# A change to a kernel

A Trainium2 kernel in raw Bass. Each change is traced through the code before it is run; then its result is given, and at the end why.

## The inputs

From the reference program:

~~~python
D_MODEL = 1024
BATCH = 1
SEQ = 512
DEPTH = 2
N_MIXERS = 2
N_A_LAYERS = (DEPTH + 1) // 2
N_B_LAYERS = DEPTH // 2
GDN_HEADS = 8
GDN_DK = 128
GDN_DV = 128
GDN_CONV = 4
GDN_CHUNK = 64
GDN_HK = GDN_HEADS * GDN_DK
GDN_HV = GDN_HEADS * GDN_DV
GDN_IN = 2 * GDN_HK + 2 * GDN_HV + 2 * GDN_HEADS
GDN_CONV_CH = 2 * GDN_HK + GDN_HV
DSW_GROUPS = ((128, 1), (512, 4), (2048, 16))
DSW_N_GROUPS = len(DSW_GROUPS)
DSW_HEADS = 8
DSW_DH = 64
DSW_HG = DSW_HEADS * DSW_DH
DSW_IN = 3 * DSW_N_GROUPS * DSW_HG
REL_BUCKETS = 32
REL_MAX_DIST = 2048
REL_HEADS = DSW_N_GROUPS * DSW_HEADS
FFN_HIDDEN = -(-8 * D_MODEL // (3 * 256)) * 256
RMS_EPS = 1e-6
HEAD_DIM = 64
ROPE_THETA = 10000.0
NORM_EPS = 1e-6
NEG = -1e30
BRANCH_W = D_MODEL // 2
N_BRANCH = 4
NSA_HEADS = BRANCH_W // HEAD_DIM
NSA_KV = 2
NSA_R = NSA_HEADS // NSA_KV
CMP_LEN = 32
CMP_STRIDE = 16
CMP_HIDDEN = 256
SEL_LEN = 64
SEL_TOPK = 16
NSA_WINDOW = 512
SEL_Q_CHUNK = 32
FORCE_BONUS = 1e3
SWA_KV = 2
Q_BLOCK = 128
def setup_inputs(seed=0):
    out = dict(first_inputs(seed))
    for name, value in second_inputs(seed + 1).items():
        if name != "x":
            out[name + "_2"] = value
    return out
def setup_inputs(seed=0):
    import zlib
    import numpy as np
    out = dict(_drawn_inputs(seed))
    spreads = {}
    factors = {'norm_mix': 2.973,
     'gdn_out_norm': 4.472,
     'dsw_q_norm': 27.738,
     'dsw_k_norm': 21.986,
     'swa_sinks_2': 200.0,
     'conv_b_2': 200.0,
     'conv_ln_b_2': 200.0,
     'ffn_conv_b_2': 69.671,
     'norm_ffn': 6.61,
     'rel_bias': 3.225,
     'norm_mix_pre_2': 4.893,
     'norm_mix_post_2': 28.946,
     'norm_ffn_pre_2': 13.969,
     'norm_ffn_post_2': 28.574,
     'nsa_cmp_pos_2': 60.165,
     'conv_ln_g_2': 64.0,
     'pool_scale_2': 11.294,
     'nsa_cmp_w1_2': 2.726}
    for name, (base, spread) in spreads.items():
        noise = np.random.default_rng([zlib.crc32(name.encode()), seed]).standard_normal(out[name].shape)
        drawn = base * np.exp(spread * noise) if base else spread * noise
        out[name] = jnp.asarray(drawn.astype(out[name].dtype))
    for name, factor in factors.items():
        out[name] = (out[name] * factor).astype(out[name].dtype)
    return out
~~~

## The kernel

This version passes the check below. Parts that the changes do not touch are left out, as marked.

~~~python
import math
from contextlib import ExitStack, contextmanager
import numpy as np
import concourse.bass as bass
from concourse import mybir
from concourse.alu_op_type import AluOpType as ALU
F32 = mybir.dt.float32
ACT = mybir.ActivationFunctionType
LOG_AND_EXP, GELU, SILU = 6, 11, 18
NEG_TOP = -3.0e38
AX = mybir.AxisListType
ds = bass.ds
P = 128
S = 512
D = 1024
KT = D // P
# ... lines 17 to 20 left out
GH, GDK, GCONV, GC = 8, 128, 4, 128
# ... lines 22 to 24 left out
NCH = S // GC
# ... lines 26 to 56 left out
    near, far = row % HC, col[:, :HC]
# ... lines 58 to 104 left out
    def __init__(self, engine, sem, base=0):
        self.engine, self.sem, self.base, self.n = engine, sem, base, 0
# ... lines 107 to 112 left out
        self.nc, self.ins, self.out = nc, ins, out
# ... lines 114 to 124 left out
        self.slots = [sb(f"weight_slot{i}", [P, SLOT]) for i in range(2)]
# ... lines 126 to 137 left out
        self.ps = ctx.enter_context(nc.psum_tensor("psum", [P, 8, 512], F32))
# ... lines 139 to 149 left out
        bank, used = self.banks[self.turn], self.banks[1 - self.turn]
# ... lines 151 to 160 left out
def stream_weights(sp, c, steps, loads, loaded, done, first=0, ahead=0):
# ... lines 162 to 166 left out
def multiply_steps(pe, c, steps, dmas, loaded, done, freed, tiles, kt, weights, moving, ready=None, ready_from=0,
                   first=0, landed=0):
# ... lines 169 to 184 left out
def columns(w, n0, n):
    return w.rearrange("(k p) n -> p k n", p=P)[:, :, ds(n0, n)]
def set_up(c, ring, vec_rows, w_ab, scalars):
    nc, ins = c.nc, c.ins
# ... lines 189 to 202 left out
    for layer in range(DEPTH):
        pos = ins["nsa_cmp_pos_2"]
        vectors(f"cmp_pos{layer}", (pos[layer, 0, :, :], pos[layer, 1, :, :]))
    loads, at = [], 0
# ... lines 207 to 219 left out
    early = [x for x in loads if x[0] < 2]
# ... lines 221 to 333 left out
    def __init__(self, c, sems, rows=5, columns=7):
        self.c, self.rows, self.columns = c, rows, columns
        self.spaced, self.multiplied, self.kept, self.turned, self.biased = sems
        self.standing = c.slots[1][:, SLOT - 2 * self.WIDE * KT:SLOT].rearrange("p (k n) -> p k n", k=KT)
# ... lines 338 to 345 left out
    def load(self, engine, ring, n, half):
        ks = slice(half * (KT // 2), (half + 1) * (KT // 2))
        engine.dma_start(ring[self.place(n)][:, ks, :], columns(self.c.ins["w_ada"][0, :, :], n * 512, 512)[:, ks, :]
                         ).then_inc(self.c.ada_loaded[self.place(n)], 16)
    def multiply(self, pe, i, n, tile):
        c, nc = self.c, self.c.nc
        for k in range(KT):
            part = self.WIDE * (k % 4)
            last = nc.tensor.matmul(c.ps[part:part + self.WIDE, self.rows, :], self.standing[:, k, self.CENTRE - i:self.CENTRE - i + self.WIDE],
                                    tile[:, k, :], start=(i == 0 and k < 4), stop=(i == n - 1 and k >= KT - 4))
        last.then_inc(self.multiplied, 1)
# ... lines 357 to 379 left out
    def __init__(self, c, sems, diagonal, gain, shift=None, bank=0):
        self.c, self.diagonal, self.gain, self.shift, self.bank = c, diagonal, gain, shift, bank
        self.diagonal_ready, self.spread, self.scaled, self.ready = sems
    def scalar(self, act):
        c, nc = self.c, self.c.nc
        if self.shift is not None:
            for k in range(KT):
                act.wait_ge(self.scaled, k + 1)
                nc.scalar.activation(c.h[:, k, :], c.h[:, k, :], ACT.Identity, bias=self.shift(k)).then_inc(self.ready, 1)
# ... lines 389 to 401 left out
NORM_BANK, FFN_BANK, ENERGY_BANK, BUSY_BANK = 3, 7, 1, 2
# ... lines 403 to 408 left out
    def __init__(self, c, sems, square, total, bank):
        self.c, self.square, self.total, self.bank = c, square, total, bank
        self.squared, self.summed, self.spread, self.rooted = sems
    def square_tile(self, act, n, s, ap):
        act.wait_ge(self.summed, n + 1)
        self.c.nc.scalar.activation(self.square[:, s, :], ap, ACT.Square).then_inc(self.squared, 1)
# ... lines 415 to 433 left out
    def root(self, act):
        c, of = self.c, self.c.ps[:, self.bank, :]
        act.wait_ge(self.spread, 1)
        c.nc.scalar.activation(of, of, ACT.Ln, bias=c.eps[:, :], scale=1.0 / D).then_inc(self.rooted, 1)
        act.wait_ge(self.rooted, 1)
        c.nc.scalar.activation(of, of, ACT.Exp, scale=-0.5).then_inc(self.rooted, 1)
    def begin(self, dve):
        dve.sem_inc(self.summed, 1)
        self.c.nc.vector.memset(self.total[:, :], 0.0).then_inc(self.summed, 1)
    def add_tile(self, dve, n, s):
        dve.wait_ge(self.squared, n + 1)
        dve.wait_ge(self.summed, n + 2)
        self.c.nc.vector.tensor_tensor(self.total[:, :], self.total[:, :], self.square[:, s, :], ALU.add).then_inc(self.summed, 1)
# ... lines 447 to 450 left out
    def __init__(self, c, load, kt, moving, loaded, done, freed, **before):
        self.c, self.load, self.kt, self.moving = c, load, kt, moving
        self.loaded, self.done, self.freed, self.before = loaded, done, freed, before
        self.first = before.get("first", 0)
    @staticmethod
    def tile(slot, kt):
        return slot[:, SLOT - kt * P:SLOT].rearrange("p (k n) -> p k n", k=kt)
    def sync(self, sp, ahead=0):
        stream_weights(sp, self.c, KT, lambda n, slot: [(self.tile(slot, self.kt), self.load(n))],
            self.loaded, self.done, self.first, ahead)
# ... lines 461 to 464 left out
        def tile(n, s):
            dve.wait_ge(self.done, n + (self.first + 3))
            finish(n, self.c.ps[:, 4 * s, :]).then_inc(self.freed, 1)
# ... lines 468 to 474 left out
    def scalar(self, act, stats):
        load_table(self.c.nc, act, LOG_AND_EXP)
        for n in range(KT):
            act.wait_ge(self.freed, self.first + n + 3)
            stats.square_tile(act, n, n % 2, self.c.x[:, n, :])
        stats.root(act)
# ... lines 481 to 483 left out
        stats = RowStats(c, sems[4:8], square, total, FFN_BANK)
# ... lines 485 to 508 left out
class SevenProducts:
    BLOCKS = 4
    A11, A12, A21, A22, S1, S2, S4 = range(7)
    S3 = 2
    P1, P2, P6, P7, P4, P5, P3 = 0, 1, 2, 3, 4, 6, 7
    HALF = S // 2
    KH = FT // 2
    CHUNKS = ((0, 4), (4, 4), (8, 3))
    PAIRS = KT // 2
    first_copied = None
    WHOLE = 2
    def __init__(self, c, sems, hidden, sums_in, sums_hidden, work):
        self.c, self.hidden, self.sums_in, self.sums_hidden, self.work = c, hidden, sums_in, sums_hidden, work
        self.loaded = sems[0:2]
        self.before = 0
        self.folded, self.half_done, self.done, self.combined, self.t_in, self.t_hidden, self.multiplied, self.link = sems[2:10]
    def block(self, slot, b, kc=4):
        return slot[:, b * 512:b * 512 + kc * P]
    def operand(self, hidden, name, k):
        at = {"b11": 0, "b21": 0, "b22": 1, "t3": 1}
        if name in at:
            far = name in ("b21", "b22")
            of = self.hidden if hidden else self.c.h
            return of[:, k + far * (self.KH if hidden else KT // 2), at[name] * self.HALF:(at[name] + 1) * self.HALF]
        return (self.sums_hidden if hidden else self.sums_in)[:, ("t1", "t2", "t4").index(name), k, :]
    @staticmethod
    def tile_in(c, s, g):
        return c.slots[s][:, g * D:(g + 1) * D].rearrange("p (k n) -> p k n", k=KT)
    def sync(self, sp, load_in, load_out, ahead=False):
# ... lines 538 to 557 left out
    def gpsimd(self, pool, whole=False, lead=False):
        c, nc = self.c, self.c.nc
        def fold(s, kc, before):
# ... lines 561 to 586 left out
        c, nc, at = self.c, self.c.nc, slice(q * self.HALF, (q + 1) * self.HALF)
# ... lines 588 to 615 left out
    def begin(self, pe):
        pe.sem_inc(self.done, 2)
# ... lines 618 to 632 left out
        def products(s, bank, hidden, k0, kc, begin, end, folds, first=False):
# ... lines 634 to 672 left out
    def sum_input(self, dve, n, ready):
        h, nc, N = self.c.h, self.c.nc, KT // 2
        b11, b12 = h[:, 0:N, 0:self.HALF], h[:, 0:N, self.HALF:S]
        b21, b22 = h[:, N:KT, 0:self.HALF], h[:, N:KT, self.HALF:S]
        t1, t2, t4 = (self.sums_in[:, j, :, :] for j in range(3))
# ... lines 678 to 682 left out
    def sum_inputs_early(self, dve, ready):
        h, nc, N = self.c.h, self.c.nc, KT // 2
        b11, b12 = h[:, 0:N, 0:self.HALF], h[:, 0:N, self.HALF:S]
        b21, b22 = h[:, N:KT, 0:self.HALF], h[:, N:KT, self.HALF:S]
        t1, t2, t4 = (self.sums_in[:, j, :, :] for j in range(3))
# ... lines 688 to 693 left out
    def sum_inputs_late(self, dve, steps=WHOLE):
        h, nc, N = self.c.h, self.c.nc, KT // 2
        b12, b22 = h[:, 0:N, self.HALF:S], h[:, N:KT, self.HALF:S]
        dve.wait_ge(self.done, 2 + steps)
        nc.vector.tensor_tensor(b12, b22, b12, ALU.subtract).then_inc(self.t_in, 1)
    def whole_taken(self, dve):
        dve.sem_inc(self.combined, 4)
        dve.sem_inc(self.link, 4)
    def sum_hidden(self, dve, i):
        nc = self.c.nc
        near, far = self.hidden[:, ds(i, 1), :], self.hidden[:, ds(i + self.KH, 1), :]
        b11, b12 = near[:, :, 0:self.HALF], near[:, :, self.HALF:S]
        b21, b22 = far[:, :, 0:self.HALF], far[:, :, self.HALF:S]
        t1, t2, t4 = (self.sums_hidden[:, j, ds(i, 1), :] for j in range(3))
        dve.wait_ge(self.multiplied, i * 2 + (2 + self.before))
        nc.vector.tensor_tensor(t1, b12, b11, ALU.subtract).then_inc(self.t_hidden, 1)
        dve.wait_ge(self.t_hidden, i * 4 + 1)
        nc.vector.tensor_tensor(t2, b22, t1, ALU.subtract).then_inc(self.t_hidden, 1)
        nc.vector.tensor_tensor(b12, b22, b12, ALU.subtract).then_inc(self.t_hidden, 1)
        dve.wait_ge(self.t_hidden, i * 4 + 2)
        nc.vector.tensor_tensor(t4, b21, t2, ALU.subtract).then_inc(self.t_hidden, 1)
    def combine(self, dve, n, bank, half, full, c1, c2):
        c, nc = self.c, self.c.nc
        p = lambda r: c.ps[:, 4 * bank + r // 2, (r % 2) * self.HALF:(r % 2 + 1) * self.HALF]
        u2, u3, u4 = (self.work[:, j, :] for j in range(3))
        near, far = slice(0, self.HALF), slice(self.HALF, S)
        def put(to, at, x, y):
            nc.vector.tensor_tensor(to[..., at], x, y, ALU.add).then_inc(self.combined, 1)
        dve.wait_ge(self.half_done, half)
        if self.first_copied is None:
            nc.vector.tensor_copy(u4, p(self.P1)).then_inc(self.link, 1)
            dve.wait_ge(self.link, n * 4 + 1)
        else:
            dve.wait_ge(self.first_copied, n + 1)
            dve.sem_inc(self.link, 1)
        put(c1, near, u4, p(self.P2))
        nc.vector.tensor_tensor(u2, u4, p(self.P6), ALU.add).then_inc(self.link, 1)
        dve.wait_ge(self.link, n * 4 + 2)
        nc.vector.tensor_tensor(u3, u2, p(self.P7), ALU.add).then_inc(self.link, 1)
        dve.wait_ge(self.link, n * 4 + 3)
        put(c2, near, u3, p(self.P4))
        dve.wait_ge(self.done, full)
        nc.vector.tensor_tensor(u4, u2, p(self.P5), ALU.add).then_inc(self.link, 1)
        put(c2, far, u3, p(self.P5))
        dve.wait_ge(self.link, n * 4 + 4)
        put(c1, far, u4, p(self.P3))
    def combine_in(self, dve, i, s, c1, c2):
        self.combine(dve, i * 2 + s, s, i * 2 + (s + 1), i * 2 + (s + 3), c1, c2)
# ... lines 742 to 749 stand in the diff
class LayerAhead:
    HALVES = 2 * ADA_FIRST
    def __init__(self, c, ctx, layer, tile, scratch):
        sb = lambda name, shape: ctx.enter_context(c.nc.sbuf_tensor(name, shape, F32))
        self.c, self.layer, self.scratch = c, layer, scratch
        self.tile = tile.rearrange("p (h k) n -> p h k n", h=2)
        self.scaled = sb("tile_rows", [P, ADA_FIRST, S])
        self.table = sb("bias_table", [BUCKETS + 1, WG * WH])
        self.rows = sb("bias_rows_here", [WH, 4, 256])
# ... lines 759 to 764 left out
    def load_table(self, act):
        c = self.c
        act.dma_start(self.table[0:BUCKETS, :], c.ins["rel_bias"]).then_inc(self.table_loaded, 16)
        act.dma_start(self.hot[:, :, :], c.const("buckets", BUCKETS + 1).rearrange("b (g n) -> b g n", g=4)).then_inc(self.table_loaded, 16)
# ... lines 769 to 798 left out
        for at in (2 * part, 2 * part + 1):
# ... lines 800 to 819 left out
        at, b = 4 * ADA_TILES * self.layer, c.column("b_ada") + 4 * ADA_TILES * self.layer
# ... lines 821 to 824 left out
def swiglu(c, layer, ahead=None):
    nc = c.nc
    w_in, w_out = c.ins["w_ffn_in"][layer, :, :], c.ins["w_ffn_out"][layer, :, :]
    with c.nc.sbuf_tensor(f"ffn_hidden{layer}", [P, FT, S], F32) as hidden:
        with c.stage(gate=[P, 2, S], up=[P, 2, S], total=[P, S], square=[P, 2, S], sums_in=[P, 3, KT // 2, S // 2],
                     sums_hidden=[P, 3, FT // 2, S // 2], work=[P, 3, S // 2]) as (
                block, sems, gate, up, total, square, sums_in, sums_hidden, work):
            gated, added, energy_done, energy_kept = sems[10:12] + sems[20:22]
# ... lines 833 to 836 left out
            stats = RowStats(c, sems[16:20], square, total, NORM_BANK)
# ... lines 838 to 957 left out
class DecayRows:
    G, E, B = range(3)
    AB, COLS, VECS = 4, 4, (7, 6)
    def __init__(self, c, sems, st, ring, vec_rows, decay_rows, decay_cols, w_ab, scalars):
# ... lines 962 to 968 left out
        self.work, self.stacked, self.row = st["qk"][0:GH, 1:5, :], st["qk"][:, 5, :], st["qk"][:, 6, :]
# ... lines 970 to 982 left out
    def load(self, sp, i):
        for half in range(2):
            self.ada.load(sp, self.ring, ADA_FIRST + i, half)
    def modulate(self, pe, i):
        n = ADA_FIRST + i
        at = Modulation.place(n)
# ... lines 989 to 999 left out
        work, stacked, decay_rows, scalars = self.work, self.stacked, self.decay_rows, self.scalars
        link = Links(act, self.links[0])
# ... lines 1002 to 1027 left out
        work, decay_rows, scalars = self.work, self.decay_rows, self.scalars
        link = Links(dve, self.links[1])
# ... lines 1030 to 1050 left out
    def finish(self, dve):
        c, nc = self.c, self.c.nc
        self.ada.add_bias(dve, ADA_FIRST, ADA_ROWS)
        dve.wait_ge(self.turned, 1)
        nc.vector.tensor_copy(self.decay_cols[:, :, :].rearrange("p t (q h) -> p t q h", h=GH),
                              c.ps[:, self.COLS, :].rearrange("p (t q n) -> p t q n", t=TT, q=4)[:, :, :, 0:GH])
class HeadProducts(SevenProducts):
    def __init__(self, c, sems):
        self.c = c
        self.loaded = sems[0:2]
        self.folded, self.half_done, self.done, self.combined, self.t_in, self.link = sems[2:8]
        self.sums_in = c.x[:, 0:6, :].rearrange("p a s -> p (a s)").rearrange("p (j k n) -> p j k n", j=3, k=KT // 2)
        self.work = c.x[:, 6:8, :].rearrange("p a s -> p (a s)").rearrange("p (j n) -> p j n", j=4)
    def sync(self, sp):
        with sp.Fori(0, GH - 1) as i:
            for pair in range(2):
                sp.wait_ge(self.done, i * 2 + (pair + 1))
                pair_weights(self.c, sp, i + 1, pair, self.loaded[pair])
    def fold(self, pool, n, pair):
        nc, b, at = self.c.nc, lambda j: self.block(self.c.slots[pair], j), n * 8 + 4 * pair
# ... lines 1071 to 1078 left out
        for pair in range(2):
# ... lines 1080 to 1085 left out
    def multiply(self, pe, n, pair, which, first=False):
        c, nc, at = self.c, self.c.nc, n * 8 + 4 * pair
        OPERANDS = {self.P1: (self.A11, "b11"), self.P2: (self.A12, "b21"), self.P6: (self.S2, "t2"), self.P7: (self.S3, "t3"),
                    self.P4: (self.A22, "t4"), self.P5: (self.S1, "t1"), self.P3: (self.S4, "b22")}
# ... lines 1090 to 1112 left out
    def product(self, r):
        return self.c.ps[:, r // 2, (r % 2) * self.HALF:(r % 2 + 1) * self.HALF]
# ... lines 1115 to 1117 left out
        nc, p, at, step = self.c.nc, self.product, n * 8 + 4 * pair, n * 2 + pair
        u2, u3, u4 = (self.work[:, j, :] for j in range(3))
        near = slice(0, self.HALF)
# ... lines 1121 to 1130 left out
        nc, p, at, step = self.c.nc, self.product, n * 8 + 4 * pair, n * 2 + pair
        u2, u3, u4 = (self.work[:, j, :] for j in range(3))
        far = slice(self.HALF, S)
# ... lines 1134 to 1138 left out
def gdn_heads(c, st, ring, vec_rows, decay_rows, decay_cols, w_ab, scalars):
    nc = c.nc
    G, E, B = range(3)
    with c.stage(two_qkv=[P, 2, 3, S], picks=[BETA_ROWS.stop, 2, P], hot=[BETA_ROWS.stop, GH], chunkmask=[P, P]) as (
            block, sems, two_qkv, picks, hot, chunkmask):
        rows = DecayRows(c, sems[31:55], st, ring, vec_rows, decay_rows, decay_cols, w_ab, scalars)
        root = vec_rows.rearrange("p t n -> p (t n)").rearrange("p (a s) -> p a s", a=2)
# ... lines 1146 to 1152 left out
        (P1, P2, P6, P7, P4, P5, P3) = (seven.P1, seven.P2, seven.P6, seven.P7, seven.P4, seven.P5, seven.P3)
# ... lines 1154 to 1238 left out
        def _(act):
# ... lines 1240 to 1251 left out
            def begin(n, s):
# ... lines 1253 to 1291 left out
        def _(dve):
            cw = c.column("gdn_conv")
            dve.sem_inc(freed, 2)
            def convolve(n, s, tiles):
# ... lines 1296 to 1298 left out
                for t in tiles:
                    dve.wait_ge(filtered, n * 3 + t + 1)
                    for back in range(1, GCONV):
                        ins = nc.vector.scalar_tensor_tensor(
# ... lines 1303 to 1309 left out
            def head(n, s, follow):
# ... lines 1311 to 1339 left out
                    nc.vector.tensor_scalar(st["kbg"][:, ds(n, 1), at], c.ps[:, 5, at], decay_cols[:, t, ds(n + 2 * GH, 1)], None, ALU.mult)
# ... lines 1341 to 1344 left out
                    nc.vector.tensor_scalar(st["vb"][:, ds(n, 1), at], c.ps[:, 6, at], decay_cols[:, t, ds(n + 1 * GH, 1)], None, ALU.mult)
# ... lines 1346 to 1352 left out
                near, far = (st["lt"][half, ds(n, 1), :].rearrange("p a (t n) -> p (a t) n", t=TT) for half in (slice(HC, P), slice(0, HC)))
                nc.vector.tensor_tensor(near, made[0:HC, :, :], decay[0:HC, :, :], ALU.mult)
                nc.vector.tensor_tensor(far[:, :, 0:HC], made[HC:P, :, HC:P], decay[HC:P, :, HC:P], ALU.mult).then_inc(freed, 1)
# ... lines 1356 to 1370 left out
            rows.finish(dve)
            seven.combine_early(dve, 0, 1, raw[2], z(0))
            seven.combine_late(dve, 0, 1, raw[2], z(0))
            with dve.Fori(0, GH // 2 - 1) as i:
                head(i * 2, 0, True)
# ... lines 1376 to 1381 stand in the diff
    nw, og = st["lt"], st["qd"]
    with c.stage(levels=[P, LEVELS, HC], masked=[P, 2, S], pairs=[P, 2, S], inner=[P, 2, S], scaled=[P, ADA_LATE, S],
                 stats=[P, 3, GH]) as (block, sems, levels, masked, pairs, inner, scaled, stats):
        normed, tile = scaled[:, 0:2, :], c.slots[1][:, :].rearrange("p (a k n) -> p a k n", a=2, k=KT // 2)
        (mask_ready, pair_ready, started, turned, x_done, x_copied, yz_done, cleared, tu_ready,
         w_done, w_copied, v_done, v_copied, o_done, squared, summed, rooted, inverted, norm_ready, o_turned, gated,
         s_done, s_ready, widened) = sems[:24]
# ... lines 1389 to 1396 stand in the diff
        square = pairs
        LAST = LEVELS - 2
        BLOCKS = (slice(0, HC), slice(HC, P))
        CROSSED = ((BLOCKS[0], BLOCKS[1]), (BLOCKS[1], BLOCKS[0]))
        W = TT * HC
        CHUNKS = [slice(t * HC, (t + 1) * HC) for t in range(TT)]
# ... lines 1403 to 1412 left out
        def _(sp):
            sp.dma_start(levels[:, :, :], c.const("levels").rearrange("p (l n) -> p l n", l=LEVELS)).then_inc(consts, 16)
            sp.dma_start(c.x[:, :, :], c.kept).then_inc(x_back, 16)
            for j in range(ADA_LATE):
                for half in range(2):
                    if j:
                        sp.wait_ge(taken, 2 * (j - 1) + half + 1)
                    sp.dma_start(tile[:, half, :, :], columns(c.ins["w_ada"][0, :, :], (ADA_FIRST + ADA_ROWS + j) * 512, 512)
                                 [:, half * (KT // 2):(half + 1) * (KT // 2), :]).then_inc(half_loaded[half], 16)
# ... lines 1422 to 1430 stand in the diff
                if h >= 4:
                    pool.wait_ge(turned, h - 3)
                nc.gpsimd.tensor_tensor(tiles(pair_of[h % 4]), lower[:, h, :, 0:HC],
# ... lines 1434 to 1440 left out
            pool.sem_inc(next_cleared, 1)
# ... lines 1442 to 1454 left out
            for k in range(KT):
# ... lines 1456 to 1461 left out
                    pool.wait_ge(pool_link, 2 * k)
                    nc.gpsimd.tensor_tensor(to, to, row, ALU.add).then_inc(pool_link, 1)
                if at == KT // 2 - 1:
# ... lines 1465 to 1473 stand in the diff
                if h >= 2:
                    pe.wait_ge(t_begun, h)
# ... lines 1476 to 1523 left out
                    last = nc.tensor.matmul(c.ps[:, 6 + h % 2, at], st["kbg"][:, h, at], uu[:, h, at], start=True, stop=True)
# ... lines 1525 to 1559 left out
                    last = nc.tensor.matmul(to, uu[:, h, at], st["vb"][:, h, at], start=True, stop=(n == 0))
# ... lines 1561 to 1577 left out
            def updates(n, f):
                at = slice(n * P, (n + 1) * P)
# ... lines 1580 to 1584 left out
            def turn_out(n, f):
                pe.wait_ge(norm_ready, 2 * n + f + 1)
                if n:
                    pe.wait_ge(gated, 2 * n - 1 + f)
                else:
                    pe.wait_ge(w_copied, GH)
                for j in range(HALF):
                    last = nc.tensor.transpose(c.ps[:, 6 + f, j * P:(j + 1) * P], normed[:, f, j * P:(j + 1) * P], c.ident[:, :])
                last.then_inc(o_turned, 1)
            pe.wait_ge(w_copied, GH)
# ... lines 1595 to 1600 stand in the diff
                    values(n, 1)
                    if n == 0:
                        sum_tiles()
# ... lines 1604 to 1606 left out
                if n < NCH - 1:
                    updates(n, 0)
                if n < NCH:
# ... lines 1610 to 1625 stand in the diff
        def _(act):
            def start(h):
                act.wait_ge(turned, h + 1)
                nc.scalar.activation(tu[:, h, :, :], c.ps[:, 4:6, 0:W] if h == 1 else c.ps[:, 6:8, 0:W], ACT.Copy).then_inc(t_begun, 1)
            def copy_inner(i, h):
                j, at = i * GH + h, slice(0, P) if i < LAST else BLOCKS[1]
# ... lines 1632 to 1642 left out
            for h in range(GH + 2):
# ... lines 1644 to 1651 left out
                if h >= 2:
                    act.wait_ge(w_done, h - 1)
                    nc.scalar.activation(nw[:, h - 2, P:S], c.ps[:, 6 + h % 2, P:S], ACT.Copy, scale=-1.0).then_inc(w_copied, 1)
# ... lines 1655 to 1665 left out
            def roots(n, f):
# ... lines 1667 to 1669 left out
                hs = slice(f * HALF, (f + 1) * HALF)
                nc.scalar.activation(stats[:, 1, hs], stats[:, 0, hs], ACT.Sqrt, bias=c.eps[:, :], scale=1.0 / P).then_inc(rooted, 1)
            for n in range(NCH):
                copy_values(n, 0)
                copy_values(n, 1)
                for f in range(2):
                    squares(n, f)
                    roots(n, f)
# ... lines 1678 to 1684 stand in the diff
                nc.vector.tensor_tensor(first, levels[:, LEVELS - 1:LEVELS, :].to_broadcast([P, TT, HC]),
                                        first, ALU.subtract).then_inc(started, 1)
            def level(i, h):
# ... lines 1688 to 1694 left out
            def scale_row(i, k):
# ... lines 1696 to 1704 left out
                if at == KT // 2 - 1:
                    dve.wait_ge(ada_link, i * KT + (k + 1))
                    dve.sem_inc(taken, 1)
# ... lines 1708 to 1736 left out
            def normalise(n, f):
                hs = slice(f * HALF, (f + 1) * HALF)
# ... lines 1739 to 1741 left out
                nc.vector.tensor_reduce(stats[:, 0, hs], square[:, f, :].rearrange("p (h d) -> p h d", d=P), AX.X, ALU.add
                                        ).then_inc(summed, 1)
                dve.wait_ge(rooted, 2 * n + f + 1)
                nc.vector.reciprocal(stats[:, 2, hs], stats[:, 1, hs]).then_inc(inverted, 1)
# ... lines 1746 to 1748 left out
                nc.vector.tensor_tensor(normed[:, f, :].rearrange("p (h d) -> p h d", d=P),
                                        c.ps[:, 2 + f, :].rearrange("p (h d) -> p h d", d=P),
                                        stats[:, 2, hs].unsqueeze(2).to_broadcast([P, HALF, P]), ALU.mult).then_inc(norm_ready, 1)
            def gate(n, f):
                hs, at = slice(f * HALF, (f + 1) * HALF), slice(n * P, (n + 1) * P)
                gain = c.column("gdn_out_norm")
                dve.wait_ge(o_turned, 2 * n + f + 1)
                nc.vector.scalar_tensor_tensor(og[:, hs, at], c.ps[:, 6 + f, :].rearrange("p (h d) -> p h d", d=P),
                                               c.vec[:, gain:gain + 1], st["z"][:, hs, at], ALU.mult, ALU.mult).then_inc(gated, 1)
            for n in range(NCH + 1):
# ... lines 1759 to 1761 left out
                for f in range(2):
                    if n < NCH - 1:
# ... lines 1764 to 1769 stand in the diff
    nc = c.nc
    with ExitStack() as ctx:
        sb = lambda name, shape: ctx.enter_context(nc.sbuf_tensor(name, shape, F32))
        st = {"z": sb("silu_z", [P, GH, S]), "qd": sb("q_decayed", [P, GH, S]), "qk": sb("qk_decayed", [P, GH, S]),
              "lt": sb("l_transposed", [P, GH, S]), "kbg": sb("keys_beta_decay", [P, GH, S]),
              "kd": sb("keys_to_end", [P, GH, S]), "vb": sb("values_beta", [P, GH, S]),
              "ends": sb("decay_of_chunks", [P, GH, NCH])}
        ring = [st[name][:, :, :] for name in ("z", "qd", "qk", "lt", "kbg", "kd", "vb")]
        with (nc.sbuf_tensor("decay_rows", [BETA_ROWS.stop, 3, S], F32) as rows, nc.sbuf_tensor("decay_cols", [P, TT, 4 * GH], F32) as cols,
              nc.sbuf_tensor("vector_rows", [P, 8, P], F32) as vec_rows, nc.sbuf_tensor("decay_scalars", [GH, 4], F32) as scalars):
# ... lines 1780 to 1782 left out
        gdn_core(c, layer, st, c.slots[0][:, :].rearrange("p (h a n) -> p h a n", h=GH, a=2), c.h[:, :, :])
def load_table(nc, act, table):
    act.add_instruction(mybir.InstLoadActFuncSet(name=nc.get_next_instruction_name(), act_func_set_id=table, engine=act.engine))
# ... lines 1786 to 1789 left out
def window_part(c, engine, m, part, loaded):
    g, n, w = m // (WH // 2), m % (WH // 2), c.ins["dsw_w_in"][0, :, :]
    engine.dma_start(c.slots[m % 2][:, part * D:(part + 1) * D].rearrange("p (k n) -> p k n", k=KT),
                     columns(w, n * P + (part * WG + g) * WHG, P)).then_inc(loaded, 16)
class WindowProducts(SevenProducts):
    S1, S2, S3, S4 = 6, 7, 2, 0
    PLACE = {0: (1, 0), 1: (1, 1), 2: (0, 0), 3: (0, 1), 4: (1, 0), 6: (1, 1), 7: (0, 0)}
    def __init__(self, c, sems, h_of, work, raw):
        self.c, self.h_of, self.work, self.raw = c, h_of, work, raw
        (self.first_done, self.half_done, self.late_done, self.done, self.combined, self.t_in, self.t_late, self.link,
         self.folded) = sems
        self.sums_in = c.x[:, :, :].rearrange("p a s -> p (a s)").rearrange("p (j k n) -> p j k n", j=4, k=KT // 2)
    def sum_group(self, engine, of, g, done):
        h, N = self.h_of[g], KT // 2
        b11, b12 = h[:, 0:N, 0:self.HALF], h[:, 0:N, self.HALF:S]
        b21, b22 = h[:, N:KT, 0:self.HALF], h[:, N:KT, self.HALF:S]
        t1, t2, t3, t4 = (self.sums_in[:, j, :, :] for j in range(4))
        at = 4 * max(g - 1, 0)
        of.tensor_tensor(t1, b12, b11, ALU.subtract).then_inc(done, 1)
        engine.wait_ge(done, at + 1)
        of.tensor_tensor(t2, b22, t1, ALU.subtract).then_inc(done, 1)
        of.tensor_tensor(t3, b22, b12, ALU.subtract).then_inc(done, 1)
# ... lines 1812 to 1814 left out
        nc, b, at = self.c.nc, lambda j: self.block(self.c.slots[m % 2], j), 4 * (m - 1)
# ... lines 1816 to 1820 left out
        nc, b, at = self.c.nc, lambda j: self.block(self.c.slots[m % 2], j), 4 * (m - 1)
# ... lines 1822 to 1824 left out
    def product(self, r):
        bank, half = self.PLACE[r]
        return self.c.ps[:, bank, half * self.HALF:(half + 1) * self.HALF]
    def moving(self, m, name, k):
        if name[0] == "t":
            return self.sums_in[:, int(name[1]) - 1, k, :]
        far, half = name in ("b21", "b22"), name == "b22"
        return self.h_of[m // (WH // 2)][:, k + far * (KT // 2), half * self.HALF:(half + 1) * self.HALF]
    def multiply(self, pe, m, which):
        c, nc, at, g = self.c, self.c.nc, 4 * (m - 1), m // (WH // 2)
        OPERANDS = {self.P1: (self.A11, "b11"), self.P2: (self.A12, "b21"), self.P6: (self.S2, "t2"), self.P7: (self.S3, "t3"),
                    self.P4: (self.A22, "t4"), self.P5: (self.S1, "t1"), self.P3: (self.S4, "b22")}
        for r in which:
# ... lines 1838 to 1844 left out
            if r in (self.P6, self.P7, self.P4):
                sums = {self.P6: 2, self.P7: 3, self.P4: 4}[r]
# ... lines 1847 to 1855 left out
    def combine_early(self, dve, m, kept):
        nc, p, at = self.c.nc, self.product, 4 * (m - 1)
        u2, u3, u4 = (self.work[:, j, :] for j in range(3))
# ... lines 1859 to 1866 left out
    def combine_late(self, dve, m):
        nc, p, at = self.c.nc, self.product, 4 * (m - 1)
        u2, u3, u4 = (self.work[:, j, :] for j in range(3))
# ... lines 1870 to 1883 left out
def window_attention(c, layer, scratch, biases, o_groups, neg_max, sums, tile):
# ... lines 1885 to 1887 left out
    with c.stage(square=[P, 2, S], root=[P, 2, 8], key_root=[P, S], q_two=[P, 2, S], k_two=[P, 2, S], v_rows=[P, 2, TT, P],
# ... lines 1889 to 1902 left out
        (P1, P2, P6, P7, P4, P5, P3) = (seven.P1, seven.P2, seven.P6, seven.P7, seven.P4, seven.P5, seven.P3)
# ... lines 1904 to 2176 left out
        def _(dve):
# ... lines 2178 to 2203 left out
            def scale_part(r):
# ... lines 2205 to 2211 left out
                for k in range(2 * b, 2 * b + 2):
# ... lines 2213 to 2217 left out
                    ins = nc.vector.scalar_tensor_tensor(to, row, col, to, ALU.mult, ALU.add).then_inc(ada_link, 1)
# ... lines 2219 to 2370 left out
def dilated_attention(c, layer, ahead, scratch):
    nc = c.nc
    with ExitStack() as ctx:
        sb = lambda name, shape: ctx.enter_context(nc.sbuf_tensor(name, shape, F32))
# ... lines 2375 to 2420 left out
    def __init__(self, c, sems, sums_in, work, raw):
        self.c, self.sums_in, self.work, self.raw = c, sums_in, work, raw
        self.first_done, self.half_done, self.combined, self.h_summed, self.link, self.folded = sems
# ... lines 2424 to 2445 left out
    def product(self, r):
        return self.c.ps[:, self.BANKS[r // 2], (r % 2) * self.HALF:(r % 2 + 1) * self.HALF]
# ... lines 2448 to 2551 left out
            def load(g, j):
                sp.wait_ge(projected, g * 4 + (j + 1))
                attend_step(c, sp, layer, g, j, STEPS[j], HALVES, WIDE, loaded[j % 2])
# ... lines 2555 to 2992 left out
    def __init__(self, c, sems, loaded, done, sums_in, work):
        self.c, self.loaded, self.done, self.sums_in, self.work = c, loaded, done, sums_in, work
        self.folded, self.half_done, self.combined, self.t_in, self.link = sems
# ... lines 2996 to 3122 left out
            def tile(s, t):
                return c.slots[s][:, t * D:(t + 1) * D].rearrange("p (k n) -> p k n", k=KT)
# ... lines 3125 to 3266 left out
    def __init__(self, c, sems, out, gain, square, total, diagonal, next_norm=True):
        self.next_norm = next_norm
        self.c, self.out, self.gain, self.square, self.total, self.diagonal = c, out, gain, square, total, diagonal
        (self.kept, self.squared, self.crossed, self.summed, self.turned, self.rooted, self.inverted, self.diagonal_ready, self.spread,
         self.scaled, self.pool_added, self.link, self.next_ready, self.late_squared, self.z_summed) = sems
        self.kinds = slice(0, 3 if next_norm else 1)
# ... lines 3273 to 3334 left out
    def begin(self, dve):
        dve.sem_inc(self.summed, 1)
        self.c.nc.vector.memset(self.total[:, self.kinds, :], 0.0).then_inc(self.summed, 1)
# ... lines 3338 to 3403 left out
    def __init__(self, c, sems, q, room, gain):
        self.c, self.q, self.gain = c, q, gain
        self.total, self.late, self.diagonal, self.next_diagonal = room
        (self.turned, self.rooted, self.inverted, self.diagonal_ready, self.spread, self.scaled, self.added, self.link,
         self.z_summed, self.next_ready, self.next_spread, self.ready) = sems
        self.tokens, self.columns = slice(q * self.HS, (q + 1) * self.HS), slice(q * self.TQ, (q + 1) * self.TQ)
# ... lines 3410 to 3435 left out
    def root(self, act):
        c = self.c
        act.wait_ge(self.turned, 1)
        c.nc.scalar.activation(self.small(0), c.ps[:, self.Y_BANK, 0:self.TQ], ACT.Sqrt, bias=c.eps[:, :], scale=1.0 / D).then_inc(self.rooted, 1)
# ... lines 3440 to 3488 left out
    def __init__(self, c, sems, room, post, gain):
        HalfTail.__init__(self, c, sems[3:], 1, room, gain)
        self.post = post
        self.late_squared, self.late_kept, self.late_done = sems[0:3]
# ... lines 3493 to 3534 left out
    def __init__(self, c, sems, operands, work):
        self.c, self.operands, self.work = c, operands, work
        self.loaded = (sems[LOAD0], sems[LOAD1]) + tuple(sems[30:32])
        self.folded, self.half_done, self.done, self.combined, self.link, self.first_done, self.first_copied = sems[32:39]
        self.summed = sems[39:43]
# ... lines 3540 to 3543 left out
    def block(self, n, j):
        return self.buffer(n)[:, j * self.KB:(j + 1) * self.KB]
# ... lines 3546 to 3578 left out
    def operand(self, b, name, k):
        b11, t3, b21, b22 = self.quarters(b)
        at = {"b11": b11, "t3": t3, "b21": b21, "b22": b22}
        if name in at:
            return at[name][:, k, :]
        return self.operands[b][1][:, ("t1", "t2", "t4").index(name), k, :]
# ... lines 3585 to 3810 left out
        def combine(i, m):
            ffn.combine_out(dve, i, m, c.h[:, ds(i * 2 + m, 1), :], c.h[:, ds(i * 2 + (m + ffn.PAIRS), 1), :])
# ... lines 3813 to 3827 left out
    def __init__(self, c, sems, out, gain, square, total, diagonal, rows):
        AddNormedPairs.__init__(self, c, sems, out, gain, square, total, diagonal, False)
        self.rows = rows
        self.x_turned, self.x_copied, self.z_turned, self.made, self.stored = (
            self.diagonal_ready, self.spread, self.scaled, self.pool_added, self.next_ready)
# ... lines 3833 to 4030 left out
~~~

## The check

Each version is built for the chip and then run in the instruction-level simulator with its race detector on. The run must end, and the outputs must be finite and agree with the reference within bounds. A version can fail by a data race, a semaphore race, a deadlock, NaN or inf, wrong values, a read of memory that it has not written, or a refusal by the build. The simulator fills memory that was never written with NaN and refuses most reads of bytes that still belong to an earlier tile. The race detector takes semaphore waits and drains, with what follows from them, as order. Queue order serves between TensorE's matmuls and transposes, except in the row-tile case below; on another engine it does not order a compute instruction's write after an earlier compute instruction's read, whatever the distance. It also counts as data races, when nothing orders them, two engines on one PSUM bank and 32-partition quadrant, reads included; two matmuls from different row tiles of one tiling mode into one bank and quadrant; and two Pool instructions in which different Q7 cores both read or both write the same 16 partitions, the cores being counted from each operand's start partition. A wait on an engine's compute instruction covers its earlier compute instructions. Most reads of SBUF or PSUM bytes last written under another tensor's name are refused, padding included.

## Change 1, to the kernel above

~~~diff
--- before.py
+++ after.py
@@ -742,8 +742,8 @@
     def combine_out(self, dve, i, m, c1, c2):
         self.combine(dve, i * 2 + (m + FT), m, i * 2 + (m + FT + 1), i * 6 + (3 * m + FT + 5), c1, c2)
 COPIES = 16
-def first_ffn_weights(c, sp, layer):
-    for s in range(2):
+def first_ffn_weights(c, sp, layer, steps=range(2)):
+    for s in steps:
         for g in range(2):
             sp.dma_start(SevenProducts.tile_in(c, s, g), columns(c.ins["w_ffn_in"][layer, :, :], s * (FT // 2) * P + g * F1, P)
                          ).then_inc(c.next_sems()[(LOAD0, LOAD1)[s]], 16)
@@ -1376,6 +1376,110 @@
                 head(i * 2 + 1, 1, True)
             head(GH - 2, 0, True)
             head(GH - 1, 1, False)
+class CoreOut(SevenProducts):
+    def __init__(self, c, sems, o, sums, work, tiles):
+        self.c, self.o, self.work, self.tiles = c, o, work, tiles
+        self.sums_in = sums.rearrange("p (j k n) -> p j k n", j=3, k=KT // 2)
+        self.loaded = sems[0:2]
+        self.folded, self.half_done, self.fifth_done, self.done, self.combined, self.t_in, self.link, self.finished = sems[2:10]
+    def load(self, sp, pair):
+        for g in range(2):
+            sp.dma_start(self.tile_in(self.c, pair % 2, g), columns(self.c.ins["gdn_w_out"][0, :, :], (2 * pair + 1 - g) * P, P)
+                         ).then_inc(self.loaded[pair % 2], 16)
+    def operand(self, hidden, name, k):
+        at = {"b11": 0, "b21": 0, "b22": 1, "t3": 1}
+        if name in at:
+            return self.o[:, k + (name in ("b21", "b22")) * (KT // 2), at[name] * self.HALF:(at[name] + 1) * self.HALF]
+        return self.sums_in[:, ("t1", "t2", "t4").index(name), k, :]
+    def fold(self, pool, pair):
+        nc, b, at = self.c.nc, lambda j: self.block(self.c.slots[pair % 2], j), 4 * pair
+        pool.wait_ge(self.loaded[pair % 2], 32 * (pair // 2 + 1))
+        nc.gpsimd.tensor_tensor(b(self.S1), b(self.A21), b(self.A22), ALU.add).then_inc(self.folded, 1)
+        pool.wait_ge(self.folded, at + 1)
+        nc.gpsimd.tensor_tensor(b(self.S2), b(self.S1), b(self.A11), ALU.subtract).then_inc(self.folded, 1)
+        nc.gpsimd.tensor_tensor(b(self.SUM3), b(self.A11), b(self.A21), ALU.subtract).then_inc(self.folded, 1)
+        pool.wait_ge(self.folded, at + 2)
+        nc.gpsimd.tensor_tensor(b(self.SUM4), b(self.A12), b(self.S2), ALU.subtract).then_inc(self.folded, 1)
+    SUM3, SUM4 = 6, 7
+    def product(self, pair, r):
+        r = self.P1 if r == self.P3 else r
+        return self.c.ps[:, 4 * (1 - pair % 2) + r // 2, (r % 2) * self.HALF:(r % 2 + 1) * self.HALF]
+    def multiply(self, pe, pair, which):
+        c, nc = self.c, self.c.nc
+        OPERANDS = {self.P1: (self.A11, "b11"), self.P2: (self.A12, "b21"), self.P6: (self.S2, "t2"), self.P7: (self.SUM3, "t3"),
+                    self.P4: (self.A22, "t4"), self.P5: (self.S1, "t1"), self.P3: (self.SUM4, "b22")}
+        for r in which:
+            b, name = OPERANDS[r]
+            if r == self.P1:
+                pe.wait_ge(self.loaded[pair % 2], 32 * (pair // 2 + 1))
+                if pair >= 2:
+                    pe.wait_ge(self.combined, 4 * (pair - 1))
+            if r in (self.P6, self.P7, self.P3):
+                pe.wait_ge(self.folded, 4 * pair + {self.P6: 2, self.P7: 3, self.P3: 4}[r])
+            if r in (self.P6, self.P7, self.P4):
+                pe.wait_ge(self.t_in, {self.P6: 2, self.P7: 3, self.P4: 4}[r])
+            if r == self.P3:
+                pe.wait_ge(self.combined, 4 * pair + 1)
+            for k in range(KT // 2):
+                last = nc.tensor.matmul(self.product(pair, r), self.block(c.slots[pair % 2], b)[:, k * P:(k + 1) * P],
+                                        self.operand(False, name, k), start=(k == 0), stop=(k == KT // 2 - 1))
+            if r == self.P4:
+                last.then_inc(self.half_done, 1)
+            if r == self.P5:
+                last.then_inc(self.fifth_done, 1)
+            if r == self.P3:
+                last.then_inc(self.done, 1)
+    def sum_o(self, dve):
+        o, nc, N = self.o, self.c.nc, KT // 2
+        b11, b12 = o[:, 0:N, 0:self.HALF], o[:, 0:N, self.HALF:S]
+        b21, b22 = o[:, N:KT, 0:self.HALF], o[:, N:KT, self.HALF:S]
+        t1, t2, t4 = (self.sums_in[:, j, :, :] for j in range(3))
+        nc.vector.tensor_tensor(t1, b12, b11, ALU.subtract).then_inc(self.t_in, 1)
+        dve.wait_ge(self.t_in, 1)
+        nc.vector.tensor_tensor(t2, b22, t1, ALU.subtract).then_inc(self.t_in, 1)
+        nc.vector.tensor_tensor(b12, b22, b12, ALU.subtract).then_inc(self.t_in, 1)
+        dve.wait_ge(self.t_in, 2)
+        nc.vector.tensor_tensor(t4, b21, t2, ALU.subtract).then_inc(self.t_in, 1)
+    def combine(self, dve, pair, finish, early):
+        nc, at, p = self.c.nc, 4 * pair, lambda r: self.product(pair, r)
+        u2, u3, u4, u1 = (self.work[:, j, :] for j in range(4))
+        c1, c2 = (self.tiles[:, 2 * (pair % 2) + j, :] for j in range(2))
+        near, far = slice(0, self.HALF), slice(self.HALF, S)
+        if early:
+            dve.wait_ge(self.half_done, pair + 1)
+            nc.vector.tensor_copy(u1, p(self.P1)).then_inc(self.link, 1)
+            dve.wait_ge(self.link, at + 1)
+            nc.vector.tensor_tensor(c1[:, near], u1, p(self.P2), ALU.add).then_inc(self.combined, 1)
+            nc.vector.tensor_tensor(u2, u1, p(self.P6), ALU.add).then_inc(self.link, 1)
+            dve.wait_ge(self.link, at + 2)
+            nc.vector.tensor_tensor(u3, u2, p(self.P7), ALU.add).then_inc(self.link, 1)
+            dve.wait_ge(self.link, at + 3)
+            nc.vector.tensor_tensor(c2[:, near], u3, p(self.P4), ALU.add).then_inc(self.combined, 1)
+            return
+        dve.wait_ge(self.fifth_done, pair + 1)
+        nc.vector.tensor_tensor(c2[:, far], u3, p(self.P5), ALU.add).then_inc(self.combined, 1)
+        nc.vector.tensor_tensor(u4, u2, p(self.P5), ALU.add).then_inc(self.link, 1)
+        dve.wait_ge(self.combined, 4 * pair + 3)
+        finish(2 * pair, c2).then_inc(self.finished, 1)
+        dve.wait_ge(self.done, pair + 1)
+        dve.wait_ge(self.link, at + 4)
+        nc.vector.tensor_tensor(c1[:, far], u4, p(self.P3), ALU.add).then_inc(self.combined, 1)
+        dve.wait_ge(self.combined, 4 * pair + 4)
+        finish(2 * pair + 1, c1).then_inc(self.finished, 1)
+    def vector(self, dve, finish, stats):
+        stats.begin(dve)
+        for pair in range(self.PAIRS):
+            self.combine(dve, pair, finish, True)
+            if pair:
+                for s in range(2):
+                    stats.add_tile(dve, 2 * pair - 2 + s, s)
+            self.combine(dve, pair, finish, False)
+    def scalar(self, act, stats):
+        load_table(self.c.nc, act, LOG_AND_EXP)
+        for n in range(KT):
+            act.wait_ge(self.finished, n + 1)
+            stats.square_tile(act, n, n % 2, self.c.x[:, n, :])
+        stats.root(act)
 def gdn_core(c, layer, st, tu, uu):
     nc = c.nc
     HALF = GH // 2
@@ -1389,8 +1493,9 @@
         consts, t_begun = sems[28:30]
         x_back, pool_link = sems[41:43]
         half_loaded, (taken, ada_link, ada_summed, ada_biased, next_cleared) = sems[34:36], sems[36:41]
-        out = ProjectOut(c, lambda n: columns(c.ins["gdn_w_out"][0, :, :], n * P, P), GH, lambda k: og[:, k, :],
-                         sems[24:26], sems[26], sems[27])
+        out_room = st["kbg"].rearrange("p h s -> p (h s)")
+        out = CoreOut(c, sems[44:54], og, out_room[:, 0:3 * D], out_room[:, 3 * D:4 * D].rearrange("p (j n) -> p j n", j=4),
+                      st["vb"])
         stats_of_x = RowStats(c, sems[30:34], pairs, normed[:, 0, :], FFN_BANK)
         state = masked[:, :, :].rearrange("p a (h d) -> p (a h) d", d=P)
         v_new = inner[:, :, :].rearrange("p a (h d) -> p (a h) d", d=P)
@@ -1422,9 +1527,15 @@
             sp.wait_ge(taken, 2 * ADA_LATE)
             sp.wait_ge(yz_done, (LAST + 1) * GH)
             sp.wait_ge(widened, GH)
+            for pair in range(2):
+                out.load(sp, pair)
+            for pair in range(2):
+                sp.wait_ge(out.done, pair + 1)
+                out.load(sp, 2 + pair)
             sp.wait_ge(next_cleared, 1)
-            first_ffn_weights(c, sp, layer)
-            out.sync(sp)
+            for step in range(2):
+                sp.wait_ge(out.done, 3 + step)
+                first_ffn_weights(c, sp, layer, (step,))
         @block.gpsimd
         def _(pool):
             def pair(h):
@@ -1465,9 +1576,12 @@
                     pool.wait_ge(pool_link, 2 * k + 1)
                     pool.wait_ge(taken, 2 * POOL_ROW + half)
                     pool.sem_inc(taken, 1)
+            for n in range(out.PAIRS):
+                if n >= 2:
+                    pool.wait_ge(out.done, n - 1)
+                out.fold(pool, n)
         @block.tensor
         def _(pe):
-            pe.sem_inc(out.done, 2)
             keep_busy(c, pe, 0, CORE_BUSY)
             def turn(h):
                 pe.wait_ge(started, h + 1)
@@ -1595,6 +1709,9 @@
             for n in range(NCH + 1):
                 if n < NCH:
                     values(n, 0)
+                if n == NCH:
+                    pe.wait_ge(gated, 4)
+                    out.multiply(pe, 0, (out.P1, out.P2))
                 if n:
                     turn_out(n - 1, 0)
                 if n < NCH:
@@ -1610,16 +1727,11 @@
                     outputs(n, 1)
                 if n < NCH - 1:
                     updates(n, 1)
-            with pe.Fori(0, KT // 2) as i:
-                for s in range(2):
-                    pe.wait_ge(out.loaded[s], i * 16 + 16)
-                    pe.wait_ge(out.freed, i * 2 + (s + 1))
-                    for k in range(GH):
-                        if s == 0 and k % HALF == 0:
-                            pe.wait_ge(gated, 2 * NCH - 1 + k // HALF)
-                        last = nc.tensor.matmul(c.ps[:, 4 * s, :], out.tile(c.slots[s], GH)[:, k, :], og[:, k, :],
-                                                start=(k == 0), stop=(k == GH - 1))
-                    last.then_inc(out.done, 1)
+            out.multiply(pe, 1, (out.P1, out.P2))
+            for n in range(2):
+                out.multiply(pe, n, (out.P6, out.P7, out.P4, out.P5, out.P3))
+            for n in range(2, out.PAIRS):
+                out.multiply(pe, n, (out.P1, out.P2, out.P6, out.P7, out.P4, out.P5, out.P3))
             stats_of_x.tensor(pe)
             keep_busy(c, pe, 2, 2)
         @block.scalar
@@ -1678,7 +1790,6 @@
             out.scalar(act, stats_of_x)
         @block.vector
         def _(dve):
-            dve.sem_inc(out.freed, 2)
             def start(h):
                 dve.wait_ge(pair_ready, h + 1)
                 first = tiles(pair_of[h % 4])
@@ -1764,6 +1875,9 @@
                         advance(n, f)
                     if n < NCH:
                         normalise(n, f)
+            dve.wait_ge(w_copied, GH)
+            dve.wait_ge(gated, 2 * NCH)
+            out.sum_o(dve)
             dve.wait_ge(x_back, 16)
             out.vector(dve, add_gated(c, layer, 2), stats_of_x)
 def gated_deltanet(c, layer):
~~~

### Trace

1. Hunks in order.
- `first_ffn_weights` gains `steps`, default `range(2)`.
- New class `CoreOut`: seven products over `gdn_w_out`, slots 0 and 1, PSUM banks 0-7, ten semaphores.
- In `gdn_core`, `out` becomes `CoreOut(c, sems[44:54], og, ...)`, with sums and work in `st["kbg"]` and result tiles in `st["vb"]`.
- SP: four pair loads, then FFN weights one step at a time.
- Pool: four folds.
- PE: `out.done` seed removed, pair 0's P1/P2 moved to n == NCH, the rest after the loop.
- DVE: `freed` seed removed, `sum_o` added.

2. Semaphores. `sems[44:54]` gives `loaded` 44-45 and eight names on 46-53. Printed users of this stage stop at 42 (`sems[41:43]`). `DecayRows` takes `sems[31:55]`, so indices this high appear to exist. The old seeds of 2 belonged to `out.done` and `out.freed`; all new counts start at zero: `half_done >= pair+1`, `done >= pair+1`, `finished >= n+1`. No wait still expects the seed.

3. Shapes. `kbg` holds 8*512 = 4096 columns. Sums take 3072 = 3*4*256 and work takes 1024 = 4*256. Blocks 0-7 at 512 columns fill 4096. Slot 1 is also viewed as 2*4*512 = 4096, so SLOT holds them. All operands of Pool are SBUF.

4. Algebra. `load` puts column tile 2p+1 at g=0 (A11, A12) and tile 2p at g=1 (A21, A22). S1=A21+A22, S2=S1-A11, SUM3=A11-A21, SUM4=A12-S2. t1=b12-b11, t2=b22-t1, t3=b22-b12, t4=b21-t2. Then c1 near is P1+P2, c2 near is P1+P6+P7+P4 (the sign is folded into t4), c2 far is u3+P5, and c1 far is P1+P6+P5+P3. These are the right Winograd sums. `finish(2*pair, c2)` and `finish(2*pair+1, c1)` match the load order.

5. Is `kbg` free when `sum_o` writes it? Its printed reader is PE's `st["kbg"][:, h, at]` matmul, copied out by ACT under `w_copied`. DVE waits `w_copied, GH`, so all eight heads are through. `vb` is read by `values`. DVE waits `gated` at 8, and gate(3,1) needed `o_turned` 8 from PE, which was issued after every `values`. Both regions are dead.

6. `og` in `sum_o`. The gates' writes are covered by `gated >= 8`. t1 reads b12; `t_in >= 1` precedes the in-place b12 write. t4 waits `t_in >= 2`. PE's P7 reads the updated b12 under the name t3 after `t_in >= 3`; P4 waits 4. P1 and P2 read only columns 0-255, which `sum_o` never writes.

7. Early P1/P2 of pair 0 at n = 4. Columns 0-255 are chunks 0 and 1, gated at counts 1-4, and the code waits `gated, 4`. Could it deadlock? `turn_out(2, 1)` waits `gated` at 2*2-1+1 = 4 in trip n = 3, so the value is already reached. `loaded[0] >= 32` needs SP past `taken`, `yz_done` and `widened`. Those concern the solve and the late modulation tiles, and nothing printed ties them to trip 4.

8. Bank for that early product: 4*(1-0)+0 = 4. Who reads bank 4 earlier? `tu` copies by ACT long before. The banks of `values`, `outputs` and `updates` are left out; `normalise` reads 2+f and `turn_out` writes 6+f. If bank 4 belongs to updates, the last is n = 2 and its state must be advanced before trip 3's products. If it belongs to values, the outputs of trip 3 would need the copy. No printed line shows a conflict, but this cannot be closed on printed lines alone.

9. Remaining banks. Pair 1 P1/P2 use bank 0; P6/P7 use 1, P4 uses 2, P5 uses 3. These later ones sit behind `t_in`, hence behind all gates. Pair 0 puts P4 in 6 and P5 in 7, also after `t_in`, so gate's reads of 6 and 7 are over. P3 takes P1's place in the bank where P2 is read, after `combined >= 4p+1`, whose instruction is the P2 reader; the P1 copy precedes it. DVE meanwhile reads other banks. Pair 2 waits `combined >= 4`, the c1 far add, which is the last PSUM read of pair 0; pair 3 waits 8.

10. Zero regions. P2's start clears bits of P1's bank. The Trainium skill's PSUM page says `first_mm` clears bits and not data over the bank, and P1's group has already ended. P3's start is harmless for the same reason.

11. Folds. Pool waits `loaded` 32 or 64, then `folded` at+1 before S2 and at+2 before SUM4. Fold 2 waits `done >= 1`. PE's P3 of pair 0 had waited `folded >= 4`, so both Pool's reads and PE's reads of slot 0 are over, and the same holds for SP's reload. Fold 3 and load 3 use `done >= 2`. Each load adds 2*16, so 32 and 64 are full counts; the second batch starts only after PE and Pool consumed the first.

12. DVE hazards. Pair 0: link 1 copy, 2 u2, 3 u3, 4 u4; combined 1-4. Late u3/u2 reads are behind link 3. The closing `combined >= 4p+4` covers all work reads before pair p+1 overwrites u1. Tiles are reused at pair 2: the earlier finishes precede pair 1's last `combined` wait on the same engine. RAW into finish has `combined` 4p+3 and 4p+4.

13. Progress. PE pair 0 P3 needs early(0), which needs `half_done` 1, issued before. Pair 1 P3 needs combined 5, from early(1), after late(0) and add tiles 0 and 1, which need ACT's squares at `finished` 1 and 2. Pair 2 needs SP and Pool at `done` 1. Pair 3 needs combined 8, from late(1). No cycle.

14. Statistics. `vector` adds tiles 0-5 only; tiles 6 and 7 are not added. Are they lost? ACT still squares them into `pairs`, slots 0 and 1, which remain intact. Whether `stats_of_x.tensor` multiplies those two squares itself or waits for all eight adds is in left-out lines, as is the old `ProjectOut.vector` tail. Nothing printed contradicts the first reading. `begin`'s memset of `normed[:, 0, :]` follows `o_turned` 8.

15. Tail. FFN step 0 waits `done` 3 and step 1 waits 4, each the last user of its slot, after `next_cleared`. `keep_busy(c, pe, 2, 2)` follows `stats_of_x.tensor`; if that waits for add_tile(5), early(3)'s read of P4 in bank 2 is covered.

16. Weighing. Counts, algebra, slots and in-place sums close. The riskiest new access is the early write of bank 4, guarded by `pe.wait_ge(gated, 4)` and PE's earlier waits in trip 3. The unseen treatment of squares 6 and 7 is the other doubt. The forecast is that the version will pass.

Verdict before the run: it passes the check (chance of passing: 77 in 100).

### Result

The version passed the check. It also gave the right result on a Trainium2 chip.

## Why change 1 passed

A near version failed with a data race:

~~~text
PsumBankConflict: PSUM bank conflict (core 0): DVE READ(psum) and the earlier PE WRITE(psum) both use PSUM bank 7, partitions 0-31, and nothing orders them: the earlier instruction is PE instruction #2142 and engine DVE is only synchronized with PE instructions through #2138.
Prior Instruction I-4141 :  PE Matmult out=[dt.float32@psum_set+3840:[[4096, 128], [1, 256]]] in=[dt.float32@q_decayed_set+3840:[[4096, 128], [1, 256]], dt.float32@weight_slot0_set+3968:[[4096, 128], [1, 128]]] start_tensor_calc=False stop_tensor_calc=True tile_size=(128, 128) tile_position=(0, 0)  update:S[bank1_49]++1
[cut]
~~~

From that version to this one:

~~~diff
--- before.py
+++ after.py
@@ -1403,4 +1403,5 @@
     SUM3, SUM4 = 6, 7
     def product(self, pair, r):
+        r = self.P1 if r == self.P3 else r
         return self.c.ps[:, 4 * (1 - pair % 2) + r // 2, (r % 2) * self.HALF:(r % 2 + 1) * self.HALF]
     def multiply(self, pe, pair, which):
@@ -1418,4 +1419,6 @@
             if r in (self.P6, self.P7, self.P4):
                 pe.wait_ge(self.t_in, {self.P6: 2, self.P7: 3, self.P4: 4}[r])
+            if r == self.P3:
+                pe.wait_ge(self.combined, 4 * pair + 1)
             for k in range(KT // 2):
                 last = nc.tensor.matmul(self.product(pair, r), self.block(c.slots[pair % 2], b)[:, k * P:(k + 1) * P],
@@ -1447,6 +1450,6 @@
             nc.vector.tensor_copy(u1, p(self.P1)).then_inc(self.link, 1)
             dve.wait_ge(self.link, at + 1)
+            nc.vector.tensor_tensor(c1[:, near], u1, p(self.P2), ALU.add).then_inc(self.combined, 1)
             nc.vector.tensor_tensor(u2, u1, p(self.P6), ALU.add).then_inc(self.link, 1)
-            nc.vector.tensor_tensor(c1[:, near], u1, p(self.P2), ALU.add).then_inc(self.combined, 1)
             dve.wait_ge(self.link, at + 2)
             nc.vector.tensor_tensor(u3, u2, p(self.P7), ALU.add).then_inc(self.link, 1)
~~~

The easiest place to break is P3, multiplied while DVE still combines. `P5, P3 = 6, 7` and `r // 2` put both in one bank, bank 7 for pair 0. DVE reads P5 after `fifth_done`, while PE has already gone on to P3.

The near version's message fits that pair. Output offset 3840 is 7·512+256, P3's place. Weight offset 3968 is 7·512+3·128, the last block of `SUM4`. #2138 is four matmuls before #2142, so it is P5's last. The DVE read is therefore likely one of the two adds with `p(self.P5)`.

Here `r = self.P1 if r == self.P3 else r` moves P3 to bank 4 for pair 0, and `pe.wait_ge(self.combined, 4 * pair + 1)` holds it until P1 has been copied and P2 read. DVE's remaining reads are P6 and P7 in bank 5, P4 in bank 6 and P5 in bank 7. Pair 1 has the same layout in banks 0 to 3. Putting the c1 near add before u2 only releases P3 sooner.

The deciding rule, in the message and in the Trainium skill's PSUM page, is that two engines must be ordered per bank and 32-partition quadrant, even at disjoint columns.

The trace in hindsight. The forecast was right. Step 9 decided it: P3 in P1's place, behind `combined >= 4p+1`, while DVE reads other banks.

Step 13 is false where it puts early(1) after "add tiles 0 and 1": after late(0), `vector` runs early(1), then adds tiles 0 and 1, then runs late(1). So `combined` 5 does not depend on those adds; there is still no cycle.

Step 8 (earlier users of bank 4) and step 14 (squares 6 and 7) rested on left-out lines; step 15's `keep_busy` order did too. The pass settles all three for the simulator, and the correct result on the chip agrees. In step 14, ACT's last square waits `summed >= 8`, which 2 plus six adds reach.

To carry over. When PE is allowed to run ahead of a DVE combine, list the PSUM bank of each product still to be read and check that no later matmul writes that bank, even in its other half, before a wait on the last such read, unless DVE's read itself waits until that matmul is done.
